# Merging the S5 input-row transposes and the short-kernel products of the layer-0 MLP phase into one set of matmuls, with a combined C/identity operand and a new PSUM layout

A Trainium2 kernel in raw Bass, reviewed for correctness before it was run.

## The reference

~~~python
import math
import jax, jax.numpy as jnp
from jax import lax
import numpy as np
D_MODEL = 2048
BATCH = 1
SEQ = 256
DEPTH = 2
CHUNK = 64
EPS = 1e-6
D_MIX = D_MODEL
D_LRU = D_MIX // 2
LRU_BLOCKS = 16
LRU_BLOCK = D_LRU // LRU_BLOCKS
CONV_WIDTH = 4
LRU_C = 8.0
HEAD_DIM = 64
N_Q_HEADS = (D_MIX - D_LRU) // HEAD_DIM
N_KV_HEADS = 2
Q_PER_KV = N_Q_HEADS // N_KV_HEADS
Q_DIM = N_Q_HEADS * HEAD_DIM
KV_DIM = N_KV_HEADS * HEAD_DIM
IN_COLS = 2 * D_LRU + Q_DIM + 2 * KV_DIM
WINDOW = 128
WINDOW_CHUNKS = WINDOW // CHUNK
S5_GROUP = 16
S5_GROUPS = D_MODEL // S5_GROUP
S5_STATE = 64
D_FF = 4 * D_MODEL
N_EVEN = (DEPTH + 1) // 2
N_ODD = DEPTH // 2
NEG_INF = -1e30
kernel_name = "hybrid_rglru_swa_sink_s5_trunk"
def rmsnorm(x, g):
    xf = x.astype(jnp.float32)
    y = xf * lax.rsqrt(jnp.mean(xf * xf, axis=-1, keepdims=True) + EPS) * g.astype(jnp.float32)
    return y.astype(x.dtype)
def _linear_combine(c1, c2):
    a1, b1 = c1
    a2, b2 = c2
    return a1 * a2, a2 * b1 + b2
def causal_depthwise_conv(x, w, b):
    L = x.shape[1]
    xp = jnp.pad(x, ((0, 0), (CONV_WIDTH - 1, 0), (0, 0)))
    y = b + xp[:, 0:L] * w[0]
    for k in range(1, CONV_WIDTH):
        y = y + xp[:, k:k + L] * w[k]
    return y
def rg_lru(x, w_a, b_a, w_x, b_x, lam):
    B_, L, _ = x.shape
    xf = x.astype(jnp.float32)
    xb = xf.reshape(B_, L, LRU_BLOCKS, LRU_BLOCK)
    r = jax.nn.sigmoid(jnp.einsum('blhi,hij->blhj', xb, w_a.astype(jnp.float32)).reshape(B_, L, D_LRU)
                       + b_a.astype(jnp.float32))
    i = jax.nn.sigmoid(jnp.einsum('blhi,hij->blhj', xb, w_x.astype(jnp.float32)).reshape(B_, L, D_LRU)
                       + b_x.astype(jnp.float32))
    log_a = -LRU_C * r * jax.nn.softplus(-lam.astype(jnp.float32))
    a = jnp.exp(log_a)
    u = jnp.sqrt(-jnp.expm1(2.0 * log_a)) * (i * xf)
    _, h = lax.associative_scan(_linear_combine, (a, u), axis=1)
    return h
def swa_sink_attention(q, k, v, q_gain, k_gain, sinks):
    B_, L = q.shape[:2]
    n_chunks = L // CHUNK
    q = rmsnorm(q.astype(jnp.float32), q_gain)
    k = rmsnorm(k.astype(jnp.float32), k_gain)
    v = v.astype(jnp.float32)
    qc = q.reshape(B_, n_chunks, CHUNK, N_KV_HEADS, Q_PER_KV, HEAD_DIM)
    def band(t):
        t = t.reshape(B_, n_chunks, CHUNK, N_KV_HEADS, HEAD_DIM)
        tp = jnp.pad(t, ((0, 0), (WINDOW_CHUNKS - 1, 0), (0, 0), (0, 0), (0, 0)))
        return jnp.concatenate([tp[:, s:s + n_chunks] for s in range(WINDOW_CHUNKS)], axis=2)
    kb, vb = band(k), band(v)
    chunk_idx = jnp.arange(n_chunks)[:, None]
    key_slot = jnp.arange(WINDOW_CHUNKS * CHUNK)[None, :] // CHUNK
    valid = chunk_idx >= (WINDOW_CHUNKS - 1 - key_slot)
    scores = jnp.einsum('bnqkgd,bnjkd->bnkgqj', qc, kb) * (HEAD_DIM ** -0.5)
    scores = jnp.where(valid[None, :, None, None, None, :], scores, NEG_INF)
    sink = sinks.astype(jnp.float32).reshape(N_KV_HEADS, Q_PER_KV)[None, None, :, :, None, None]
    m = jnp.maximum(jnp.max(scores, axis=-1, keepdims=True), sink)
    p = jnp.exp(scores - m)
    denom = jnp.sum(p, axis=-1, keepdims=True) + jnp.exp(sink - m)
    o = jnp.einsum('bnkgqj,bnjkd->bnqkgd', p / denom, vb)
    return o.reshape(B_, L, Q_DIM)
def s5_grouped(u, lam_re, lam_im, log_step, b_re, b_im, c_re, c_im, d_skip):
    B_, L, _ = u.shape
    uf = u.astype(jnp.float32).reshape(B_, L, S5_GROUPS, S5_GROUP)
    lam = lax.complex(lam_re.astype(jnp.float32), lam_im.astype(jnp.float32))
    step = jnp.exp(log_step.astype(jnp.float32))[:, None]
    lam_bar = jnp.exp(lam * step)
    b = lax.complex(b_re.astype(jnp.float32), b_im.astype(jnp.float32))
    b_bar = ((lam_bar - 1.0) / lam)[:, :, None] * b
    bu = jnp.einsum('blgh,gph->blgp', uf.astype(jnp.complex64), b_bar)
    a = jnp.broadcast_to(lam_bar, bu.shape)
    _, h = lax.associative_scan(_linear_combine, (a, bu), axis=1)
    c = lax.complex(c_re.astype(jnp.float32), c_im.astype(jnp.float32))
    y = jnp.real(jnp.einsum('blgp,ghp->blgh', h, c)) \
        + d_skip.astype(jnp.float32).reshape(S5_GROUPS, S5_GROUP) * uf
    return y.reshape(B_, L, D_MODEL)
def setup_inputs(seed: int = 0) -> dict:
    key = jax.random.key(seed)
    ks = jax.random.split(key, 32)
    f32 = jnp.float32
    nrm = lambda k, shape, s: jax.random.normal(k, shape, f32) * s
    x = jax.random.normal(ks[0], (BATCH, SEQ, D_MODEL), f32)
    mix_norm_e = 1.0 + nrm(ks[1], (N_EVEN, D_MODEL), 0.02)
    w_in_e = nrm(ks[2], (N_EVEN, D_MODEL, IN_COLS), D_MODEL ** -0.5)
    conv_w = nrm(ks[3], (N_EVEN, CONV_WIDTH, D_LRU), CONV_WIDTH ** -0.5)
    conv_b = nrm(ks[4], (N_EVEN, D_LRU), 0.01)
    lru_wa = nrm(ks[5], (N_EVEN, LRU_BLOCKS, LRU_BLOCK, LRU_BLOCK), LRU_BLOCK ** -0.5)
    lru_ba = nrm(ks[6], (N_EVEN, D_LRU), 0.01)
    lru_wx = nrm(ks[7], (N_EVEN, LRU_BLOCKS, LRU_BLOCK, LRU_BLOCK), LRU_BLOCK ** -0.5)
    lru_bx = nrm(ks[8], (N_EVEN, D_LRU), 0.01)
    a_pow = jax.random.uniform(ks[9], (N_EVEN, D_LRU), f32, 0.9, 0.999)
    s = a_pow ** (1.0 / LRU_C)
    lru_lambda = jnp.log(s) - jnp.log1p(-s)
    q_gain = 1.0 + nrm(ks[10], (N_EVEN, HEAD_DIM), 0.02)
    k_gain = 1.0 + nrm(ks[11], (N_EVEN, HEAD_DIM), 0.02)
    sinks = nrm(ks[12], (N_EVEN, N_Q_HEADS), 0.5)
    w_out_e = nrm(ks[13], (N_EVEN, D_MIX, D_MODEL), D_MIX ** -0.5)
    mix_norm_o = 1.0 + nrm(ks[14], (N_ODD, D_MODEL), 0.02)
    n_idx = jnp.broadcast_to(jnp.arange(S5_STATE, dtype=f32), (N_ODD, S5_GROUPS, S5_STATE))
    s5_lam_re = -0.5 + nrm(ks[15], (N_ODD, S5_GROUPS, S5_STATE), 0.01)
    s5_lam_im = jnp.pi * n_idx + nrm(ks[16], (N_ODD, S5_GROUPS, S5_STATE), 0.01)
    s5_log_step = jax.random.uniform(ks[17], (N_ODD, S5_GROUPS), f32, math.log(1e-3), math.log(1e-1))
    s5_b_re = nrm(ks[18], (N_ODD, S5_GROUPS, S5_STATE, S5_GROUP), (2 * S5_GROUP) ** -0.5)
    s5_b_im = nrm(ks[19], (N_ODD, S5_GROUPS, S5_STATE, S5_GROUP), (2 * S5_GROUP) ** -0.5)
    s5_c_re = nrm(ks[20], (N_ODD, S5_GROUPS, S5_GROUP, S5_STATE), 0.5)
    s5_c_im = nrm(ks[21], (N_ODD, S5_GROUPS, S5_GROUP, S5_STATE), 0.5)
    s5_d = nrm(ks[22], (N_ODD, D_MODEL), 1.0)
    w_glu = nrm(ks[23], (N_ODD, D_MODEL, 2 * D_MODEL), D_MODEL ** -0.5)
    ffn_norm = 1.0 + nrm(ks[24], (DEPTH, D_MODEL), 0.02)
    w_up = nrm(ks[25], (DEPTH, D_MODEL, D_FF), D_MODEL ** -0.5)
    w_down = nrm(ks[26], (DEPTH, D_FF, D_MODEL), D_FF ** -0.5)
    return {"x": x, "mix_norm_e": mix_norm_e, "w_in_e": w_in_e, "conv_w": conv_w, "conv_b": conv_b,
            "lru_wa": lru_wa, "lru_ba": lru_ba, "lru_wx": lru_wx, "lru_bx": lru_bx,
            "lru_lambda": lru_lambda, "q_gain": q_gain, "k_gain": k_gain, "sinks": sinks,
            "w_out_e": w_out_e, "mix_norm_o": mix_norm_o, "s5_lam_re": s5_lam_re,
            "s5_lam_im": s5_lam_im, "s5_log_step": s5_log_step, "s5_b_re": s5_b_re,
            "s5_b_im": s5_b_im, "s5_c_re": s5_c_re, "s5_c_im": s5_c_im, "s5_d": s5_d,
            "w_glu": w_glu, "ffn_norm": ffn_norm, "w_up": w_up, "w_down": w_down}
def reference(x, mix_norm_e, w_in_e, conv_w, conv_b, lru_wa, lru_ba, lru_wx, lru_bx, lru_lambda,
              q_gain, k_gain, sinks, w_out_e, mix_norm_o, s5_lam_re, s5_lam_im, s5_log_step,
              s5_b_re, s5_b_im, s5_c_re, s5_c_im, s5_d, w_glu, ffn_norm, w_up, w_down):
    B_, L, _ = x.shape
    split_at = [D_LRU, 2 * D_LRU, 2 * D_LRU + Q_DIM, 2 * D_LRU + Q_DIM + KV_DIM]
    for layer in range(DEPTH):
        j = layer // 2
        if layer % 2 == 0:
            h = rmsnorm(x, mix_norm_e[j])
            proj = h @ w_in_e[j]
            x_br, gate_br, q, k, v = jnp.split(proj, split_at, axis=-1)
            x_br = causal_depthwise_conv(x_br, conv_w[j], conv_b[j])
            y_lru = rg_lru(x_br, lru_wa[j], lru_ba[j], lru_wx[j], lru_bx[j], lru_lambda[j]) \
                * jax.nn.gelu(gate_br.astype(jnp.float32))
            y_att = swa_sink_attention(q.reshape(B_, L, N_Q_HEADS, HEAD_DIM),
                                       k.reshape(B_, L, N_KV_HEADS, HEAD_DIM),
                                       v.reshape(B_, L, N_KV_HEADS, HEAD_DIM),
                                       q_gain[j], k_gain[j], sinks[j])
            mixed = jnp.concatenate([y_lru, y_att], axis=-1).astype(x.dtype)
            x = x + mixed @ w_out_e[j]
        else:
            h = rmsnorm(x, mix_norm_o[j])
            y = s5_grouped(h, s5_lam_re[j], s5_lam_im[j], s5_log_step[j], s5_b_re[j], s5_b_im[j],
                           s5_c_re[j], s5_c_im[j], s5_d[j])
            g = jax.nn.gelu(y).astype(x.dtype) @ w_glu[j]
            val, gate = jnp.split(g, 2, axis=-1)
            x = x + val * jax.nn.sigmoid(gate)
        h = rmsnorm(x, ffn_norm[layer])
        x = x + jnp.square(jax.nn.relu(h @ w_up[layer])) @ w_down[layer]
    return x
_drawn_inputs = setup_inputs
def setup_inputs(seed=0):
    import zlib
    import numpy as np
    out = dict(_drawn_inputs(seed))
    spreads = {}
    factors = {'mix_norm_e': 6.058,
     'conv_b': 8.342,
     'lru_ba': 48.781,
     'lru_bx': 46.082,
     'q_gain': 8.0,
     'k_gain': 8.0,
     'sinks': 8.0,
     'mix_norm_o': 184.435,
     's5_lam_re': 200.0,
     'ffn_norm': 8.0}
    for name, (base, spread) in spreads.items():
        noise = np.random.default_rng([zlib.crc32(name.encode()), seed]).standard_normal(out[name].shape)
        drawn = base * np.exp(spread * noise) if base else spread * noise
        out[name] = __import__('jax').numpy.asarray(drawn.astype(out[name].dtype))
    for name, factor in factors.items():
        out[name] = (out[name] * factor).astype(out[name].dtype)
    return out
~~~

## The kernel before

This version passed the check below.

Parts that the change does not touch are left out, as marked.

~~~python
from contextlib import ExitStack, contextmanager
import math
import concourse.bass as bass
from concourse import mybir
F32 = mybir.dt.float32
F32R = mybir.dt.float32r
ACT = mybir.ActivationFunctionType
ALU = mybir.AluOpType
AX = mybir.AxisListType
P = 128
D = 2048
L = 256
KC = D // P
EPS = 1e-6
DL = D // 2
LC = DL // P
NKV = 2
NH = 2 * LC + NKV
HD = 64
CH = 64
NCH = L // CH
QKV0 = 2 * DL
LRU_C = 8.0
FF = 4 * D
QTR = FF // D
UK = 4
NU = KC // UK
TW = 2 * P
NT = 64
TPC = 4
SH = 16
CT = 4
NC4 = L // CT
NSLOT = 5
S_IN, S_OUT, S_DIR, S_COS, S_SIN, S_ALL = 0, 512, 1024, 1280, 1536, 2048
TWO_PI_INV = 1.0 / (2.0 * math.pi)
MAGIC = 1.5 * 2.0 ** 23
PI_HI = 6.28125
PI_MID = 0.0019350051879882812
PI_LO = 2.0 * math.pi - PI_HI - PI_MID
PI_CLAMP = 3.1415925
P_Q = 0
P_KV = P_Q + 4
P_XB = P_KV + 1
P_GT = P_XB + 4
P_OUT = P_GT + 4
P_MLP0 = P_OUT + 8
P_GLU = P_MLP0 + 16 * QTR
P_MLP1 = P_GLU + 16
SLOT_SUM, SLOT_ROOT, SLOT_INV, SLOT_WIDE, SLOT_Q = 1, 2, 3, 4, 5
# ... lines 51 to 53 left out
N_PCOL = 120
C_BA, C_BX, C_LAM, C_QG, C_KG = 0, 8, 16, 24, 25
N_PCOL2 = 26
N_PAR = 20
# ... lines 58 to 75 left out
def trips(eng, n, *per_trip):
    entry = [t.value for t, _ in per_trip]
    seen = [t.seen for t, _ in per_trip]
    with eng.Fori(0, n) as i:
        for (t, k), at in zip(per_trip, entry):
            t.start, t.count = at + i * k, 0
# ... lines 82 to 86 left out
def trunk_kernel(nc, x, mix_norm_e, w_in_e, conv_w, conv_b, lru_wa, lru_ba, lru_wx, lru_bx, lru_lambda,
                 q_gain, k_gain, sinks, w_out_e, mix_norm_o, s5_lam_re, s5_lam_im, s5_log_step,
                 s5_b_re, s5_b_im, s5_c_re, s5_c_im, s5_d, w_glu, ffn_norm, w_up, w_down, out):
    w_in, w_out, w_gl = w_in_e[0], w_out_e[0], w_glu[0]
    ctx = ExitStack()
    with ctx:
        def sb(name, shape, dt=F32, on=ctx):
            return on.enter_context(nc.sbuf_tensor(name, shape, dt))
        def sem(name):
            return ctx.enter_context(nc.semaphore(name))
        par_d = nc.dram_tensor("s5_params", (KC, P, S_ALL), F32, kind="Internal").ap()
        u_d = nc.dram_tensor("s5_u", (KC, P, L), F32, kind="Internal").ap()
        y_d = nc.dram_tensor("s5_y_d", (KC, P, L), F32, kind="Internal").ap()
        xT = sb("xT", [P, KC, L])
        with ExitStack() as o:
            slot = sb("slot", [P, NSLOT - 1, S_ALL], on=o)
        A1 = sb("A1", [P, KC, 2 * L], F32R)
        with ExitStack() as o:
            xc = sb("xc", [P, LC, L], on=o)
            lr = sb("lr", [P, LC, L], on=o)
# ... lines 107 to 111 left out
        A2 = sb("A2", [P, KC, 2 * L], F32R)
        raw = sb("raw", [P, NU, UK, TW])
        Wh = sb("Wh", [P, NU, UK, TW], F32R)
        Wl = sb("Wl", [P, NU, UK, TW], F32R)
        with ExitStack() as o:
            xin = sb("xin", [P, 2, D], on=o)
        with ExitStack() as o:
            bc = sb("bc", [P, 2, 2, KC * HD], on=o)
            lamp = sb("lamp", [P, 2, NT, CT], on=o)
            ep = sb("ep", [P, 2, NT, CT], on=o)
            t4 = sb("t4", [P, 4, TPC, SH, CT], on=o)
            bp = sb("bp", [P, 2, 2, TPC, SH, CT], on=o)
            ct = sb("ct", [P, 2, 2, TPC, SH], on=o)
            stg = sb("stg", [P, 2, S_ALL], on=o)
            kx = sb("kx", [P, KC, TPC * SH], on=o)
            kd1 = sb("kd1", [P, 2, TPC, SH], on=o)
        with ExitStack() as o:
            us = sb("us", [P, KC, TPC, NC4], on=o)
            us2 = sb("us2", [P, 4, TPC, NC4], on=o)
            ab = sb("ab", [P, 2, 2, TPC, 2, NC4], on=o)
            zb = sb("zb", [P, 2, TPC, 2, NC4], on=o)
            pp = sb("pp", [P, 2, 2, TPC, 2, NC4 + 1], on=o)
            yb = sb("yb", [P, 2, TPC, NC4], on=o)
            yt = sb("yt", [P, 3, L], on=o)
            uc = sb("uc", [P, 2, 2, CT, NC4], on=o)
            rss = sb("rss", [P, NC4], on=o)
        with ExitStack() as o:
            lt = sb("lt", [P, LC, L], on=o)
        qT = sb("qT", [P, LC, L])
        kvT = sb("kvT", [P, 2, L])
        with ExitStack() as o:
            li = sb("li", [P, LC, L], on=o)
        xb = sb("xb", [P, LC, L + 3])
        gT = sb("gT", [P, LC, L])
        wax = sb("wax", [P, 2, LC, P])
        with ExitStack() as o:
            la = sb("la", [P, LC, L], on=o)
        pb = sb("pb", [P, 2, NCH, P])
        pt = sb("pt", [P, 2, NCH, P])
        kd = sb("kd", [P, NKV, L])
        vw = sb("vw", [P, 3, P])
        rsel = sb("rsel", [NH, NH, HD])
        cross = sb("cross", [P, 2, 2, L])
        sq = sb("sq", [P, 2, L])
        ss = sb("ss", [P, 2, L])
        rs = sb("rs", [P, L])
        nv = sb("nv", [P, L])
        nw = sb("nw", [P, L])
        xsq = sb("xsq", [P, 2])
        slot_last = sb("slot_last", [P, S_ALL])
        ident = sb("ident", [P, P])
        ones = sb("ones", [P, P])
        hsel = sb("hsel", [P, 34])
        pcol = sb("pcol", [P, N_PCOL])
        pcol2 = sb("pcol2", [P, N_PCOL2])
        lcol = sb("lcol", [P, 2, NT])
        scol = sb("scol", [P, NT + LC])
        rot1 = sb("rot1", [P, 2, NT])
        rot4 = sb("rot4", [P, 2, NT])
        rho = sb("rho", [P, NT])
        rho4 = sb("rho4", [P, NT])
        lam = sb("lam", [P, 2, NT])
        coef = sb("coef", [P, 2, NT])
        dcol = sb("dcol", [P, NT])
        idm = sb("idm", [P, SH])
        jm = sb("jm", [P, CT])
        ls = sb("ls", [P, 6, LC])
        am = sb("am", [P, 2, 6, NCH])
        ps = ctx.enter_context(nc.psum_tensor("ps", [P, 4, 512], F32))
        px = ctx.enter_context(nc.psum_tensor("px", [P, 4, 512], F32))
# ... lines 182 to 246 left out
        scored = sem("scored")
        maxed = sem("maxed")
        expd = sem("expd")
        probs = sem("probs")
        p_t = sem("p_t")
        p_copied = sem("p_copied")
        att_o = sem("att_o")
        d_zero = sem("d_zero")
        d_loaded = sem("d_loaded")
        ct_mm = sem("ct_mm")
        ct_ready = sem("ct_ready")
        bp_ready = sem("bp_ready")
        win_mm = sem("win_mm")
        win_ready = sem("win_ready")
        kd1_ready = sem("kd1_ready")
        k_mm = sem("k_mm")
        kx_ready = sem("kx_ready")
        wout_ready = sem("wout_ready")
        uc_ready = sem("uc_ready")
        pp_zero = sem("pp_zero")
        rss_ready = sem("rss_ready")
        us_ready = sem("us_ready")
        s5_v = sem("s5_v")
        s5_rot = sem("s5_rot")
        s5_z = sem("s5_z")
# ... lines 272 to 277 left out
        zeroed = sem("zeroed")
        out_t = sem("out_t")
        out_c = sem("out_c")
        block = ctx.enter_context(nc.Block())
        braw = bc[:, 0].rearrange("p k (j h) -> p k j h", h=SH)
        craw = bc[:, 1].rearrange("p k (c n) -> p k c n", c=KC)
        kshift = bc.rearrange("p w k (c n) -> p (w k) c n", c=KC)
        kdir = stg.rearrange("p b (c n) -> p (b c) n", n=TPC * HD)
        identg = ident.rearrange("p (t g h) -> p g t h", t=TPC, g=2)
        def steps_of(c):
            return slice(TPC * c, TPC * c + TPC)
        def win_bank():
            return px[:, 0, :]
        def ct_bank():
            return px[:, 2, 0:2 * HD].rearrange("p (k n) -> p k n", k=2)
        def k_bank():
            return px[:, 1, 0:HD].rearrange("p (t h) -> p t h", t=TPC)
        def v_bank():
            return px[:, 0, :].rearrange("p (t k n) -> p t k n", t=TPC, k=2)
        def y_bank():
            return px[:, 2, 0:L].rearrange("p (t n) -> p t n", t=TPC)
        def rho_bank():
            return px[:, 1, :].rearrange("p (t k n) -> p t k n", t=TPC, k=2)
        def g_bank():
            return px[:, 3, :].rearrange("p (t k n) -> p t k n", t=TPC, k=2)
        def glu_unit(u):
            s, h = divmod(u, 2)
            return s, (P_GLU + h) % 2
        def slot_of(c):
            return slot[:, c % NSLOT, :] if c % NSLOT < NSLOT - 1 else slot_last[:, :]
        def cos_of(c):
            return slot_of(c)[:, S_COS:S_SIN].rearrange("p (t n) -> p t n", t=TPC).unsqueeze(2)\
                .to_broadcast([P, TPC, 2, NC4])
        def sin_of(c):
            return slot_of(c)[:, S_SIN:S_ALL].rearrange("p (t k n) -> p t k n", t=TPC, k=2)
        root18 = pb[0:NH, 0].rearrange("p n q -> p (n q)")[:, 0:L]
        def squares_of(j, c):
            return pt[:, j % 2].rearrange("p n q -> p (n q)")[:, c * L:c * L + L]
        def wide_root(half):
            return px[:, half // 2, (half % 2) * L:(half % 2) * L + L]
        def out_before(j):
            return {6: range(5), 7: range(5, 6), 8: range(6, 8)}[j]
        def sum_bank(n):
            return px[:, 0 if n == 3 else 3, 0:L]
        def prepared_at(c):
            return 4 + 41 * c // 15
        def gain(col):
            return pcol[:, bass.ds(col, 1)]
        def double_pairs(eng, n_pairs, body, *per_pair, first=0, last=0):
            for j in range(first):
                body(j, j % 2)
            mid = (n_pairs - first - last) // 2
            if mid:
                with trips(eng, mid, *per_pair) as i:
                    body(i * 2 + first, 0)
                    body(i * 2 + (first + 1), 1)
# ... lines 334 to 433 left out
        def _(pe):
            mm = nc.tensor.matmul
            pe.wait_ge(consts, 1)
            pe.wait_ge(gain_loaded, 16)
            nc.tensor.transpose(px[:, 3, 0:KC], prow[0:KC, :], ident[0:KC, 0:KC]).then_inc(gain_t, 1)
            def channels_major(i):
                pe.wait_ge(x_loaded[i // 2], 16)
# ... lines 441 to 493 left out
            def channel_sum(n):
                pe.wait_ge(squared, 8 * n)
                mm(sum_bank(n), ones[:, :], ss[:, 0], start=True, stop=False)
                mm(sum_bank(n), ones[:, :], ss[:, 1], start=False, stop=True).then_inc(rms_sum, 1)
            def phase(g0, n, A, **ready):
                def body(j, d):
# ... lines 500 to 588 left out
            def gates(c):
# ... lines 590 to 595 left out
                for k in range(2):
                    last = mm(px[:, c % 2, k * L:k * L + L], wax[:, k, c, :], xc[:, c, :], start=True, stop=True)
                last.then_inc(gates_mm, 1)
            def beside(n):
# ... lines 600 to 613 left out
                i, odd = divmod(n - ATT0, 2)
                if not odd and 0 <= i < LC:
                    scores(i)
                if not odd and 0 <= i - 2 < LC:
                    transpose_probs(i - 2)
                if odd and 0 <= i - 2 < LC:
                    weigh_values(i - 2)
                if 0 <= n - GATE0 < LC:
                    gates(n - GATE0)
            for g in range(P_XB, P_OUT):
                pair(g, g % 2, A1, beside=lambda s: beside((g - P_XB) * NU + s))
            pair(P_OUT, P_OUT % 2, A2, turn=2, ready=a2_ready, base=0, per_unit=4)
            double_pairs(pe, 7, lambda j, d: pair(j + (P_OUT + 1), (P_OUT + 1 + d) % 2, A2, turn=2), last=1)
            def s5_c_columns(c):
                if c == 0:
                    pe.wait_ge(bc_loaded, 64)
                if c >= 1:
                    pe.wait_ge(ct_ready, c)
                for k in range(2):
                    for g in range(2):
                        last = mm(ct_bank()[64 * g:64 * g + 64, k, :], craw[:, k, c, :], identg[:, g], start=True, stop=True)
                last.then_inc(ct_mm, 1)
            def s5_b_rows(c):
                pe.wait_ge(bp_ready, c + 1)
                if c >= 1:
                    pe.wait_ge(win_ready, c)
                for t in range(TPC):
                    for k in range(2):
                        for g in range(2):
                            own = slice(64 * g, 64 * g + 64)
                            n = (2 * t + k) * HD
                            last = mm(win_bank()[own, n:n + HD], bp[own, c % 2, k, t].rearrange("p h j -> p (h j)"),
                                      ident[own, own], start=True, stop=True)
                last.then_inc(win_mm, 1)
            def s5_kernels(c):
                pe.wait_ge(ct_ready, c + 1)
                if c >= 1:
                    pe.wait_ge(kx_ready, c)
                for t in range(TPC):
                    for k in range(2):
                        for g in range(2):
                            own = slice(64 * g, 64 * g + 64)
                            last = mm(k_bank()[own, t, :], bp[own, c % 2, k, t].rearrange("p h j -> p (h j)"),
                                      ct[own, c % 2, k, t, :], start=(k == 0), stop=(k == 1))
                last.then_inc(k_mm, 1)
            def prepare(n):
                for c in range(KC):
                    if n == prepared_at(c):
                        s5_c_columns(c)
                        s5_b_rows(c)
                    if n == prepared_at(c) + 1:
                        s5_kernels(c)
            def mlp(g0, a1_at, a1_unit, a2_at, norm, last_hook=None, hook=None):
                def up(j, d, q=0, quarter0=True):
                    pair(q * 16 + j + g0, (g0 + d) % 2, A1, a1_ready, a1_at, a1_unit)
                    if quarter0 and isinstance(j, int) and j == 0:
                        channel_sum(norm)
                def down(j, d, q=0):
                    pair(q * 16 + j + (g0 + 8), (g0 + d) % 2, A2, a2_ready, q * 8 + a2_at, 2)
                if hook:
                    for q in range(QTR - 1):
                        for j in range(8):
                            up(j, j % 2, q, q == 0)
                            hook(q * 16 + j)
# ... lines 678 to 680 left out
                else:
                    double_pairs(pe, 8, up, first=2)
                    double_pairs(pe, 8, down)
                    with pe.Fori(1, QTR - 1) as q:
                        double_pairs(pe, 8, lambda j, d: up(j, d, q, False))
                        double_pairs(pe, 8, lambda j, d: down(j, d, q))
                double_pairs(pe, 8, lambda j, d: up(j, d, QTR - 1, False))
                def last_down(j, d):
                    if last_hook and isinstance(j, int):
                        last_hook(j)
                    down(j, d, QTR - 1)
                double_pairs(pe, 8, last_down, last=2 if last_hook else 0)
            mlp(P_MLP0, 8, 2, 16, 2, hook=prepare)
            def s5_in(c):
# ... lines 695 to 698 left out
                for t in range(TPC):
                    for k in range(2):
                        for g in range(2):
                            own = slice(64 * g, 64 * g + 64)
                            n = S_IN + (2 * t + k) * HD
                            last = mm(v_bank()[own, t, k, :], slot_of(c)[own, n:n + HD], us2[own, c % 4, t, :],
                                      start=True, stop=True)
                last.then_inc(s5_v, 1)
            def s5_out(c):
# ... lines 708 to 775 left out
        def _(act):
# ... lines 777 to 785 left out
            def split(g, s):
                act.wait_ge(landed[s], (g + 1) * 16)
                if not (isinstance(g, int) and g == 0):
                    act.wait_ge(unit_done, (g - 1) * NU + (s + 1))
                fn(Wh[:, s], raw[:, s], ACT.Copy).then_inc(hi_split, 1)
            def cross_terms(d):
                fn(cross[:, d], ps[:, 2 * d:2 * d + 2, L:2 * L], ACT.Copy).then_inc(crossed, 1)
            def pair(g, d, nxt=True, before=None, beside=None):
                if nxt:
                    for s in range(NU):
# ... lines 796 to 813 left out
            for i in range(KC // 2):
                act.wait_ge(xt_done, i + 1)
                src = px[:, i % 3, :].rearrange("p (c t) -> p c t", c=2)
                fn(xT[:, 2 * i:2 * i + 2, :], src, ACT.Copy).then_inc(x_copied, 1)
                for c in range(2):
                    last = fn(A1[:, 2 * i + c, 0:L], src[:, c], ACT.Copy, scale=gain(G_MIX0 + 2 * i + c))
# ... lines 820 to 873 left out
            def beside(n):
# ... lines 875 to 895 left out
                if n == GATE0 + LC + 1:
                    for c in range(LC):
                        fn(lr[:, c], lr[:, c], ACT.Exp, scale=ls[:, 5, c:c + 1]).then_inc(lru_a, 1)
            for g in range(P_XB, P_OUT):
                pair(g, g % 2, beside=lambda s: beside((g - P_XB) * NU + s))
# ... lines 901 to 913 left out
            def store_frames(j):
                for i in out_before(j):
                    act.wait_ge(out_t, i + 1)
                    fn(xin.rearrange("p a (i d) -> p a i d", i=8)[:, :, i, :],
                       px[:, i % 2, :].rearrange("p (a d) -> p a d", a=2), ACT.Copy).then_inc(out_c, 1)
            def mlp(g0, final, hook=None, last_hook=None):
                def up(j, d, q=0, quarter0=True, beside=None):
                    pair(q * 16 + j + g0, (g0 + d) % 2, beside=beside,
                         before=rms if quarter0 and isinstance(j, int) and j == 0 else None)
                    hid.wait(act)
                    c = (g0 + d) % 2
                    hi.inc(fn(A2[:, bass.ds(j * 2, 2), 0:L], cross[:, c], ACT.Copy))
                def down(j, d, q=0, nxt=True, beside=None):
                    pair(q * 16 + j + (g0 + 8), (g0 + d) % 2, nxt=nxt, beside=beside)
                if hook:
# ... lines 929 to 933 left out
                else:
                    double_pairs(act, 8, up, (hi, 2), (hid, 2), first=2)
                    double_pairs(act, 8, down)
                    with trips(act, QTR - 2, (hi, 8), (hid, 8)) as q:
                        double_pairs(act, 8, lambda j, d: up(j, d, q + 1, False), (hi, 2), (hid, 2))
                        double_pairs(act, 8, lambda j, d: down(j, d, q + 1))
# ... lines 940 to 945 left out
                else:
                    def last_down(j, d):
                        if isinstance(j, int):
                            store_frames(j)
                        down(j, d, QTR - 1, nxt=not (isinstance(j, int) and j == 7))
                    double_pairs(act, 8, last_down, last=2)
                    store_frames(8)
            def s5_c_columns(c):
                act.wait_ge(ct_mm, c + 1)
                if c >= 2:
                    act.wait_ge(wout_ready, c - 1)
                    act.wait_ge(k_mm, c - 1)
                fn(ct[:, c % 2, 0].rearrange("p t h -> p (t h)"), ct_bank()[:, 0], ACT.Copy)
                fn(ct[:, c % 2, 1].rearrange("p t h -> p (t h)"), ct_bank()[:, 1], ACT.Copy, scale=-1.0)\
                    .then_inc(ct_ready, 1)
            def s5_b_rows(c):
                act.wait_ge(win_mm, c + 1)
                if c >= 2:
                    act.wait_ge(stg_stored[c % 2], 16 * (c // 2))
                fn(stg[:, c % 2, S_IN:S_OUT], win_bank(), ACT.Copy).then_inc(win_ready, 1)
            def prepare(n, s):
                for c in range(KC):
                    if n == prepared_at(c) + 1 and s == 1:
                        s5_c_columns(c)
                        s5_b_rows(c)
            def scaled_input(j, s):
                if j >= 1 and s == 2:
                    i, b = j - 1, (j - 1) % 2
                    xf.wait(act)
                    if i == 0:
                        act.wait_ge(kd_stored, 16)
                    if i >= 2:
                        act.wait_ge(u_stored[b], 16 * (i // 2))
                    for k in range(2):
                        last = fn(uc[:, b, k], xT[:, 2 * i + k, :].rearrange("p (n j) -> p j n", j=CT), ACT.Copy,
                                  scale=gain(G_MIX1 + 2 * i + k))
                    last.then_inc(uc_ready, 1)
                    act.wait_ge(uc_ready, i + 1)
# ... lines 984 to 986 left out
            def s5_decay(c):
                if c == 0:
                    fn(rho_bank()[:, :, :, 0], ones[:, 0:2 * TPC].rearrange("p (t k) -> p t k", t=TPC), ACT.Copy, scale=0.0)
                else:
                    act.wait_ge(s5_g, c)
                fn(rho_bank()[:, :, :, 1:NC4],
                   rho4[:, steps_of(c)].unsqueeze(2).unsqueeze(3).to_broadcast([P, TPC, 2, NC4 - 1]), ACT.Copy)\
                    .then_inc(s5_rho, 1)
            def s5_gelu(c):
# ... lines 996 to 999 left out
            def s5_high(c):
                act.wait_ge(y_loaded[c % 3], 16 * (c // 3 + 1))
                fn(A2[:, c, 0:L], yt[:, c % 3, :], ACT.Copy).then_inc(s5_hi, 1)
            rms()
            act.preload_act_table(ACT.Gelu_apprx_tanh)
# ... lines 1005 to 1045 left out
        def _(dve):
# ... lines 1047 to 1100 left out
            rs2 = rs[:, :].unsqueeze(1).to_broadcast([P, 2, L])
            def pair(g, d, nxt=True, before=None, beside=None, dest=None):
                if nxt:
                    for s in range(NU):
# ... lines 1105 to 1128 left out
            W = [s5w[:, k, :] for k in range(20)]
# ... lines 1130 to 1133 left out
            S = [ls[:, k, :] for k in range(6)]
# ... lines 1135 to 1226 left out
            for half in range(2):
                ts(sq[:, half, 0:P], ident[:, :], xsq[:, half:half + 1], None, ALU.mult).then_inc(squared, 4)
            split(2, 0)
            split(2, 1)
# ... lines 1231 to 1267 left out
            def beside(n):
# ... lines 1269 to 1272 left out
                if n == SLOT_SUM:
                    dve.wait_ge(qk_sum, 5)
                    ts(nv[0:NH, :], px[0:NH, 3, L:2 * L], 1.0 / HD, EPS, ALU.mult, ALU.add).then_inc(qk_var, 1)
                    dve.wait_ge(v_t, 1)
                    nc.vector.tensor_copy(vw[:, :, :], px[:, 2, 0:3 * P].rearrange("p (w n) -> p w n", w=3))\
# ... lines 1278 to 1339 left out
            def mlp(g0, final, hook=None):
                def up(j, d, q=0, quarter0=True, beside=None):
                    c = (g0 + d) % 2
                    pair(q * 16 + j + g0, c, beside=beside,
                         before=rms if quarter0 and isinstance(j, int) and j == 0 else None)
                    link(tt(cross[:, c], cross[:, c], rs2, ALU.mult))
                    stt(cross[:, c], cross[:, c], 0.0, cross[:, c], ALU.max, ALU.mult).then_inc(hid_ready, 1)
                    hi.wait(dve)
                    k = bass.ds(j * 2, 2)
                    tt(A2[:, k, L:2 * L], cross[:, c], A2[:, k, 0:L].bitcast(F32), ALU.subtract).then_inc(a2_ready, 1)
                def down(j, d, q=0, nxt=True, beside=None):
                    c = (g0 + d) % 2
                    pair(q * 16 + j + (g0 + 8), c, nxt=nxt, beside=beside)
# ... lines 1353 to 1359 left out
                else:
                    double_pairs(dve, 8, up, (hi, 2), (seq, 2), first=2)
                    double_pairs(dve, 8, down)
                    with trips(dve, QTR - 2, (hi, 8), (seq, 8)) as q:
                        double_pairs(dve, 8, lambda j, d: up(j, d, q + 1, False), (hi, 2), (seq, 2))
                        double_pairs(dve, 8, lambda j, d: down(j, d, q + 1))
                double_pairs(dve, 8, lambda j, d: up(j, d, QTR - 1, False), (hi, 2), (seq, 2))
                double_pairs(dve, 8, lambda j, d: down(j, d, QTR - 1,
                                                       nxt=not (final and isinstance(j, int) and j == 7)), last=2)
            def prepare(n, s):
                for c in range(KC):
                    if n == prepared_at(c) + 2 and s == 1:
                        dve.wait_ge(k_mm, c + 1)
                        dve.wait_ge(kd1_ready, c + 1)
                        tt(kx[:, c].rearrange("p (t h) -> p t h", t=TPC), k_bank(), kd1[:, c % 2], ALU.add).then_inc(kx_ready, 1)
            mlp(P_MLP0, False, prepare)
            rms()
            for j in range(CT):
                frames = rs.rearrange("p (n j) -> p j n", j=CT)[:, j]
                if j == 0:
                    link(ts(rss[:, :], frames, jm[:, 0:1], None, ALU.mult))
                else:
                    last = stt(rss[:, :], frames, jm[:, j:j + 1], rss[:, :], ALU.mult, ALU.add)
                    if j < CT - 1:
                        link(last)
            last.then_inc(rss_ready, 1)
            def s5_rotate(c):
# ... lines 1387 to 1435 left out
        def _(pool):
# ... lines 1437 to 1464 left out
            for col, src in ((C_QG, q_gain), (C_KG, k_gain)):
                for h in range(2):
                    pool.dma_start(prow2[col:col + 1, h * HD:h * HD + HD], src).then_inc(par_loaded, 16)
            pool.dma_start(lrow[0:NT, :], s5_lam_re[0].rearrange("(j g) p -> j (g p)", g=2)).then_inc(par_loaded, 16)
            pool.dma_start(lrow[NT:P, :], s5_lam_im[0].rearrange("(j g) p -> j (g p)", g=2)).then_inc(par_loaded, 16)
            pool.dma_start(srow[0:1, 0:2 * NT], s5_log_step).then_inc(par_loaded, 16)
            pool.dma_start(srow[0:1, 2 * NT:], sinks).then_inc(par_loaded, 16)
            nc.gpsimd.memset(wax[:, :, :, :], 0.0).then_inc(zeroed, 1)
            nc.gpsimd.tensor_copy(rsel[:, :, :], ident[0:NH, 0:NH].unsqueeze(2).to_broadcast([NH, NH, HD]))\
                .then_inc(zeroed, 1)
# ... lines 1475 to 1495 left out
            def norm_squares(count, skip):
                pool.wait_ge(rms_sum, count - 1)
                xf.skip(skip)
                zero_squares()
                with trips(pool, KC // 2, (xf, 1), (seq, 1), (sqd, 1)) as i:
                    xf.wait(pool)
                    add_squares(xT[:, bass.ds(i * 2, 2), :])
            pool.wait_ge(a2_ready, KC)
            nc.gpsimd.memset(dcol[:, :], 0.0).then_inc(d_zero, 1)
            for k, s5_b in enumerate((s5_b_re, s5_b_im)):
                pool.dma_start(braw[:, k], s5_b[0].rearrange("(j g) p h -> (g p) j h", g=2)).then_inc(bc_loaded, 16)
            for k, s5_c in enumerate((s5_c_re, s5_c_im)):
                pool.dma_start(craw[:, k], s5_c[0].rearrange("g h p -> (g h) p").rearrange("(c p) n -> p c n", p=P))\
                    .then_inc(bc_loaded, 16)
            pool.wait_ge(d_zero, 1)
            pool.dma_start(dcol[CT - 1::CT, :], s5_d[0].rearrange("(t q) -> q t", q=2 * SH), allow_slow_non_contiguous=True)\
                .then_inc(d_loaded, 16)
            nc.gpsimd.memset(stg[:, :, S_DIR:S_COS], 0.0).then_inc(d_zero, 1)
            norm_squares(2, 0)
            def product(out_re, out_im, a, b):
# ... lines 1516 to 1522 left out
            def power(i):
                return [lamp[:, k, :, i - 1] for k in range(2)]
            def weight(j):
                return [ep[:, k, :, j] for k in range(2)]
            pool.wait_ge(s5_small, 1)
            for k in range(2):
                link(nc.gpsimd.tensor_copy(power(1)[k], lam[:, k, :]))
                link(nc.gpsimd.tensor_copy(weight(CT - 1)[k], coef[:, k, :]))
            product(*power(2), power(1), power(1))
            product(*power(3), power(2), power(1))
            product(*power(4), power(2), power(2))
            for i in range(1, CT):
                product(*weight(CT - 1 - i), weight(CT - 1), power(i))
            pool.wait_ge(bc_loaded, 64)
            pool.wait_ge(d_loaded, 16)
            def b_powers(c):
                if c >= 2:
                    pool.wait_ge(win_mm, c - 1)
                    pool.wait_ge(k_mm, c - 1)
                braws = [braw[:, k, steps_of(c)].unsqueeze(3).to_broadcast([P, TPC, SH, CT]) for k in range(2)]
                weights = [ep[:, k, steps_of(c)].unsqueeze(2).to_broadcast([P, TPC, SH, CT]) for k in range(2)]
                link(tt(t4[:, 0], braws[0], weights[0], ALU.mult))
                link(tt(t4[:, 1], braws[1], weights[1], ALU.mult))
                link(tt(t4[:, 2], braws[0], weights[1], ALU.mult))
                link(tt(t4[:, 3], braws[1], weights[0], ALU.mult))
                tt(bp[:, c % 2, 0], t4[:, 0], t4[:, 1], ALU.subtract)
                tt(bp[:, c % 2, 1], t4[:, 2], t4[:, 3], ALU.add).then_inc(bp_ready, 1)
                if c >= 2:
                    pool.wait_ge(kx_ready, c - 1)
                tt(kd1[:, c % 2], idm[:, :].unsqueeze(1).to_broadcast([P, TPC, SH]),
                   dcol[:, steps_of(c)].unsqueeze(2).to_broadcast([P, TPC, SH]), ALU.mult).then_inc(kd1_ready, 1)
            def turns(c):
                if c >= 2:
                    pool.wait_ge(stg_stored[c % 2], 16 * (c // 2))
                cos = stg[:, c % 2, S_COS:S_SIN].rearrange("p (t n) -> p t n", t=TPC)
                sin = stg[:, c % 2, S_SIN:S_ALL].rearrange("p (t k n) -> p t k n", t=TPC, k=2)
                half = t4.rearrange("p w t h j -> p w (t h j)")
                tmp = [half[:, w, 0:TPC * NC4 // 2].rearrange("p (t n) -> p t n", t=TPC) for w in range(4)]
                tt_copy = nc.gpsimd.tensor_copy
                tt_copy(cos[:, :, 0], rot4[:, 0, steps_of(c)])
                link(tt_copy(sin[:, :, 0, 0], rot4[:, 1, steps_of(c)]))
                n = 1
                while n < NC4:
                    c0, s0 = cos[:, :, 0:n], sin[:, :, 0, 0:n]
                    ct_, st_ = [v[:, :, n - 1:n].to_broadcast([P, TPC, n]) for v in (cos, sin[:, :, 0])]
                    link(tt(tmp[0][:, :, 0:n], c0, ct_, ALU.mult))
                    link(tt(tmp[1][:, :, 0:n], s0, st_, ALU.mult))
                    link(tt(tmp[2][:, :, 0:n], s0, ct_, ALU.mult))
                    link(tt(tmp[3][:, :, 0:n], c0, st_, ALU.mult))
                    tt(cos[:, :, n:2 * n], tmp[0][:, :, 0:n], tmp[1][:, :, 0:n], ALU.subtract)
                    link(tt(sin[:, :, 0, n:2 * n], tmp[2][:, :, 0:n], tmp[3][:, :, 0:n], ALU.add))
                    n *= 2
                link(nc.gpsimd.tensor_scalar(sin[:, :, 1], sin[:, :, 0], -1.0, None, ALU.mult))
            def c_powers(c):
                pool.wait_ge(ct_ready, c + 1)
                pool.wait_ge(bp_ready, min(c + 2, KC))
                cs = [ct[:, c % 2, k].unsqueeze(3).to_broadcast([P, TPC, SH, CT]) for k in range(2)]
                ls_ = [lamp[:, k, steps_of(c)].unsqueeze(2).to_broadcast([P, TPC, SH, CT]) for k in range(2)]
                to = stg[:, c % 2, S_OUT:S_DIR].rearrange("p (t k h i) -> p t k h i", t=TPC, k=2, i=CT)
                link(tt(t4[:, 0], cs[0], ls_[0], ALU.mult))
                link(tt(t4[:, 1], cs[1], ls_[1], ALU.mult))
                link(tt(t4[:, 2], cs[1], ls_[0], ALU.mult))
                link(tt(t4[:, 3], cs[0], ls_[1], ALU.mult))
                tt(to[:, :, 0], t4[:, 0], t4[:, 1], ALU.add)
                tt(to[:, :, 1], t4[:, 2], t4[:, 3], ALU.subtract).then_inc(wout_ready, 1)
            def store(c):
                pool.wait_ge(win_ready, c + 1)
                pool.wait_ge(wout_ready, c + 1)
                pool.dma_start(par_d[c], stg[:, c % 2, :]).then_inc(stg_stored[c % 2], 16)
            b_powers(0)
            for c in range(KC):
                turns(c)
                if c + 1 < KC:
                    b_powers(c + 1)
                c_powers(c)
                store(c)
            pool.wait_ge(ct_mm, KC)
            nc.gpsimd.memset(kshift, 0.0).then_inc(d_zero, 1)
            pool.wait_ge(d_zero, 3)
            pool.wait_ge(kx_ready, KC)
            for i in range(CT):
                for j in range(i + 1):
                    pool.dma_start(kshift[j::CT, i], kx[CT - 1 - i + j::CT]).then_inc(kd_shifted, 16)
            for b in range(2):
                pool.wait_ge(stg_stored[b], 16 * (KC // 2))
            pool.wait_ge(kd_shifted, 16 * 10)
            for i in range(CT):
                last = nc.gpsimd.tensor_copy(kdir.rearrange("p c (n i) -> p i c n", i=CT)[:, i], kshift[:, i])
            link(last)
            pool.dma_start(par_d[:, :, S_DIR:S_COS].rearrange("c p n -> p c n"), kdir).then_inc(kd_stored, 16)
            pool.wait_ge(kd_stored, 16)
            nc.gpsimd.memset(pp[:, :, :, :, :, 0:1], 0.0).then_inc(pp_zero, 1)
            def input_rows(i):
                b = i % 2
# ... lines 1617 to 1631 left out
            def s5_input(c):
# ... lines 1633 to 1635 left out
                pool.wait_ge(u_loaded[i % 2], 16 * (i // 2 + 1))
                tt(us2[:, c % 4], us[:, c], rss[:, :].unsqueeze(1).to_broadcast([P, TPC, NC4]), ALU.mult).then_inc(us_ready, 1)
            def s5_turned(c):
                pool.wait_ge(s5_rot, c + 1)
# ... lines 1640 to 1657 left out
_INS = ["x", "mix_norm_e", "w_in_e", "conv_w", "conv_b", "lru_wa", "lru_ba", "lru_wx", "lru_bx", "lru_lambda",
        "q_gain", "k_gain", "sinks", "w_out_e", "mix_norm_o", "s5_lam_re", "s5_lam_im", "s5_log_step",
        "s5_b_re", "s5_b_im", "s5_c_re", "s5_c_im", "s5_d", "w_glu", "ffn_norm", "w_up", "w_down"]
_OUTS = [((1, L, D), "float32")]
def kernel(**inputs):
# ... lines 1663 to 1668 left out
    for name in _INS:
        a = _np.ascontiguousarray(inputs[name])
        arrays[f"in_{name}_dram"] = a
        args.append(nc.dram_tensor(f"in_{name}_dram", a.shape, _mybir.dt.from_np(a.dtype), kind="ExternalInput").ap())
    for i, (shape, dtype) in enumerate(_OUTS):
        dt = _mybir.dt.from_np(_np.dtype(dtype))
        args.append(nc.dram_tensor(f"out_{i}_dram", shape, dt, kind="ExternalOutput").ap())
# ... lines 1676 to 1680 left out
~~~

## The change

During the first MLP, the kernel prepares the S5 parameters for each of sixteen channel chunks. The change makes one matmul per step, part and half do two jobs. Its moving operand `cti` holds the real C columns, a 64x64 identity and the negated imaginary C columns side by side, so each product yields both the transposed B rows and one half of the convolution kernel. The Vector engine adds the two kernel halves and the diagonal, the Scalar engine copies the rows out one pair later, and each store to DRAM moves behind the next chunk's `turns`.

~~~diff
--- before.py
+++ after.py
@@ -120,9 +120,8 @@
             lamp = sb("lamp", [P, 2, NT, CT], on=o)
             ep = sb("ep", [P, 2, NT, CT], on=o)
             t4 = sb("t4", [P, 4, TPC, SH, CT], on=o)
             bp = sb("bp", [P, 2, 2, TPC, SH, CT], on=o)
-            ct = sb("ct", [P, 2, 2, TPC, SH], on=o)
             stg = sb("stg", [P, 2, S_ALL], on=o)
             kx = sb("kx", [P, KC, TPC * SH], on=o)
             kd1 = sb("kd1", [P, 2, TPC, SH], on=o)
         with ExitStack() as o:
@@ -157,8 +156,10 @@
         rs = sb("rs", [P, L])
         nv = sb("nv", [P, L])
         nw = sb("nw", [P, L])
         xsq = sb("xsq", [P, 2])
+        with ExitStack() as o:
+            cti = sb("cti", [P, 2, TPC, HD + 2 * SH], on=o)
         slot_last = sb("slot_last", [P, S_ALL])
         ident = sb("ident", [P, P])
         ones = sb("ones", [P, P])
         hsel = sb("hsel", [P, 34])
@@ -255,9 +256,9 @@
         d_loaded = sem("d_loaded")
         ct_mm = sem("ct_mm")
         ct_ready = sem("ct_ready")
         bp_ready = sem("bp_ready")
-        win_mm = sem("win_mm")
+        cti_ident = sem("cti_ident")
         win_ready = sem("win_ready")
         kd1_ready = sem("kd1_ready")
         k_mm = sem("k_mm")
         kx_ready = sem("kx_ready")
@@ -286,13 +287,13 @@
         identg = ident.rearrange("p (t g h) -> p g t h", t=TPC, g=2)
         def steps_of(c):
             return slice(TPC * c, TPC * c + TPC)
         def win_bank():
-            return px[:, 0, :]
+            return px[:, 0:2, 0:4 * (HD + SH)].rearrange("p b (t n) -> p b t n", t=2)
         def ct_bank():
             return px[:, 2, 0:2 * HD].rearrange("p (k n) -> p k n", k=2)
-        def k_bank():
-            return px[:, 1, 0:HD].rearrange("p (t h) -> p t h", t=TPC)
+        def ct_of(c, k):
+            return cti[:, c % 2, :, k * (HD + SH):k * (HD + SH) + SH]
         def v_bank():
             return px[:, 0, :].rearrange("p (t k n) -> p t k n", t=TPC, k=2)
         def y_bank():
             return px[:, 2, 0:L].rearrange("p (t n) -> p t n", t=TPC)
@@ -632,38 +633,31 @@
                 for k in range(2):
                     for g in range(2):
                         last = mm(ct_bank()[64 * g:64 * g + 64, k, :], craw[:, k, c, :], identg[:, g], start=True, stop=True)
                 last.then_inc(ct_mm, 1)
-            def s5_b_rows(c):
+            def s5_rows_and_kernels(c):
                 pe.wait_ge(bp_ready, c + 1)
+                pe.wait_ge(ct_ready, c + 1)
+                if c == 0:
+                    pe.wait_ge(cti_ident, 2)
                 if c >= 1:
                     pe.wait_ge(win_ready, c)
-                for t in range(TPC):
-                    for k in range(2):
-                        for g in range(2):
-                            own = slice(64 * g, 64 * g + 64)
-                            n = (2 * t + k) * HD
-                            last = mm(win_bank()[own, n:n + HD], bp[own, c % 2, k, t].rearrange("p h j -> p (h j)"),
-                                      ident[own, own], start=True, stop=True)
-                last.then_inc(win_mm, 1)
-            def s5_kernels(c):
-                pe.wait_ge(ct_ready, c + 1)
-                if c >= 1:
                     pe.wait_ge(kx_ready, c)
                 for t in range(TPC):
                     for k in range(2):
                         for g in range(2):
                             own = slice(64 * g, 64 * g + 64)
-                            last = mm(k_bank()[own, t, :], bp[own, c % 2, k, t].rearrange("p h j -> p (h j)"),
-                                      ct[own, c % 2, k, t, :], start=(k == 0), stop=(k == 1))
+                            n = k * (HD + SH)
+                            last = mm(win_bank()[own, t // 2, t % 2, n:n + HD + SH],
+                                      bp[own, c % 2, k, t].rearrange("p h j -> p (h j)"),
+                                      cti[own, c % 2, t, k * SH:k * SH + HD + SH], start=True, stop=True)
                 last.then_inc(k_mm, 1)
             def prepare(n):
                 for c in range(KC):
                     if n == prepared_at(c):
                         s5_c_columns(c)
-                        s5_b_rows(c)
                     if n == prepared_at(c) + 1:
-                        s5_kernels(c)
+                        s5_rows_and_kernels(c)
             def mlp(g0, a1_at, a1_unit, a2_at, norm, last_hook=None, hook=None):
                 def up(j, d, q=0, quarter0=True):
                     pair(q * 16 + j + g0, (g0 + d) % 2, A1, a1_ready, a1_at, a1_unit)
                     if quarter0 and isinstance(j, int) and j == 0:
@@ -954,20 +948,22 @@
                 act.wait_ge(ct_mm, c + 1)
                 if c >= 2:
                     act.wait_ge(wout_ready, c - 1)
                     act.wait_ge(k_mm, c - 1)
-                fn(ct[:, c % 2, 0].rearrange("p t h -> p (t h)"), ct_bank()[:, 0], ACT.Copy)
-                fn(ct[:, c % 2, 1].rearrange("p t h -> p (t h)"), ct_bank()[:, 1], ACT.Copy, scale=-1.0)\
-                    .then_inc(ct_ready, 1)
+                for k, sign in enumerate((1.0, -1.0)):
+                    last = fn(ct_of(c, k), ct_bank()[:, k].rearrange("p (t h) -> p t h", t=TPC), ACT.Copy, scale=sign)
+                last.then_inc(ct_ready, 1)
             def s5_b_rows(c):
-                act.wait_ge(win_mm, c + 1)
+                act.wait_ge(k_mm, c + 1)
                 if c >= 2:
                     act.wait_ge(stg_stored[c % 2], 16 * (c // 2))
-                fn(stg[:, c % 2, S_IN:S_OUT], win_bank(), ACT.Copy).then_inc(win_ready, 1)
+                fn(stg[:, c % 2, S_IN:S_OUT].rearrange("p (b t n) -> p b t n", b=2, t=2),
+                   win_bank()[:, :, :, SH:SH + 2 * HD], ACT.Copy).then_inc(win_ready, 1)
             def prepare(n, s):
                 for c in range(KC):
                     if n == prepared_at(c) + 1 and s == 1:
                         s5_c_columns(c)
+                    if n == prepared_at(c) + 2 and s == 1:
                         s5_b_rows(c)
             def scaled_input(j, s):
                 if j >= 1 and s == 2:
                     i, b = j - 1, (j - 1) % 2
@@ -1370,9 +1366,12 @@
                 for c in range(KC):
                     if n == prepared_at(c) + 2 and s == 1:
                         dve.wait_ge(k_mm, c + 1)
                         dve.wait_ge(kd1_ready, c + 1)
-                        tt(kx[:, c].rearrange("p (t h) -> p t h", t=TPC), k_bank(), kd1[:, c % 2], ALU.add).then_inc(kx_ready, 1)
+                        to = kx[:, c].rearrange("p (b t h) -> p b t h", b=2, t=2)
+                        diagonal = kd1[:, c % 2].rearrange("p (b t) h -> p b t h", b=2)
+                        link(tt(to, win_bank()[:, :, :, 0:SH], diagonal, ALU.add))
+                        tt(to, win_bank()[:, :, :, SH + 2 * HD:2 * SH + 2 * HD], to, ALU.add).then_inc(kx_ready, 1)
             mlp(P_MLP0, False, prepare)
             rms()
             for j in range(CT):
                 frames = rs.rearrange("p (n j) -> p j n", j=CT)[:, j]
@@ -1536,9 +1535,8 @@
             pool.wait_ge(bc_loaded, 64)
             pool.wait_ge(d_loaded, 16)
             def b_powers(c):
                 if c >= 2:
-                    pool.wait_ge(win_mm, c - 1)
                     pool.wait_ge(k_mm, c - 1)
                 braws = [braw[:, k, steps_of(c)].unsqueeze(3).to_broadcast([P, TPC, SH, CT]) for k in range(2)]
                 weights = [ep[:, k, steps_of(c)].unsqueeze(2).to_broadcast([P, TPC, SH, CT]) for k in range(2)]
                 link(tt(t4[:, 0], braws[0], weights[0], ALU.mult))
@@ -1575,9 +1573,9 @@
                 link(nc.gpsimd.tensor_scalar(sin[:, :, 1], sin[:, :, 0], -1.0, None, ALU.mult))
             def c_powers(c):
                 pool.wait_ge(ct_ready, c + 1)
                 pool.wait_ge(bp_ready, min(c + 2, KC))
-                cs = [ct[:, c % 2, k].unsqueeze(3).to_broadcast([P, TPC, SH, CT]) for k in range(2)]
+                cs = [ct_of(c, k).unsqueeze(3).to_broadcast([P, TPC, SH, CT]) for k in range(2)]
                 ls_ = [lamp[:, k, steps_of(c)].unsqueeze(2).to_broadcast([P, TPC, SH, CT]) for k in range(2)]
                 to = stg[:, c % 2, S_OUT:S_DIR].rearrange("p (t k h i) -> p t k h i", t=TPC, k=2, i=CT)
                 link(tt(t4[:, 0], cs[0], ls_[0], ALU.mult))
                 link(tt(t4[:, 1], cs[1], ls_[1], ALU.mult))
@@ -1588,15 +1586,21 @@
             def store(c):
                 pool.wait_ge(win_ready, c + 1)
                 pool.wait_ge(wout_ready, c + 1)
                 pool.dma_start(par_d[c], stg[:, c % 2, :]).then_inc(stg_stored[c % 2], 16)
+            for g in range(2):
+                own = slice(64 * g, 64 * g + 64)
+                nc.gpsimd.tensor_copy(cti[own, :, :, SH:SH + HD].rearrange("p b t n -> p (b t) n"),
+                                      ident[own, own].unsqueeze(1).to_broadcast([64, 2 * TPC, HD])).then_inc(cti_ident, 1)
             b_powers(0)
             for c in range(KC):
                 turns(c)
+                if c >= 1:
+                    store(c - 1)
                 if c + 1 < KC:
                     b_powers(c + 1)
                 c_powers(c)
-                store(c)
+            store(KC - 1)
             pool.wait_ge(ct_mm, KC)
             nc.gpsimd.memset(kshift, 0.0).then_inc(d_zero, 1)
             pool.wait_ge(d_zero, 3)
             pool.wait_ge(kx_ready, KC)
~~~

## The check

The check is the build for the chip, then a run in the instruction-level simulator with its race detector on. The run must end, and the outputs must be finite and agree with the reference within bounds. The ways it can end:

A. it passes
B. a data race: two accesses to the same memory (SBUF, PSUM or DRAM) that nothing orders, a PSUM bank conflict among them
C. a semaphore race: a wait that different increments can meet, or an increment or clear that is not ordered with a wait and can change what the wait sees
D. deadlock or hang: instructions wait on each other for ever, whether the build finds the cycle, the simulator stops, or the run times out
E. NaN or inf turns up in an output or on the way
F. wrong values: finite, but they differ from the reference by more than the check allows
G. a read of memory that was never written or still holds another tile's data, or an access out of bounds
H. the build refuses the kernel: no space, an operand or instruction that the hardware rules do not allow, or a check of the builder such as low-precision accumulation
I. the chip stops the program with an error

## The review, before the run

**Layout of the merged product.** A `cti` row is 96 columns: C real 0:16, identity 16:80, C imaginary 80:96. For k=0 the matmul reads 0:80 and writes 0:80, which is kernel half then rows. For k=1 it reads 16:96 and writes 80:160, which is rows then kernel half. The rows therefore sit at 16:144 and the kernel halves at 0:16 and 144:160, exactly the slices that ScalarE and VectorE take. Two steps fill 320 of a bank's 512 columns. Every group is `start=True, stop=True`, so clearing written-bits loses no partial sum.

**Uninitialised reads.** The identity is written for both buffers and both halves, and PE waits `cti_ident` for 2. ScalarE fills both C parts before `ct_ready`. This is safe.

**Schedule.** `prepared_at` gives 4, 6, 9, 12, 14 … 42, 45, with gaps of at least 2. The last `prepared_at(15) + 2` is 47, the final hooked pair if the omitted down loop numbers its pairs 8 to 15 of each quarter. No ScalarE slot gets both `s5_c_columns` and `s5_b_rows`.

**Deadlock.** PE at chunk c needs `bp_ready` c+1, `ct_ready` c+1, `win_ready` c and `kx_ready` c. The last two come from pair `prepared_at(c-1) + 2`, which is no later than `prepared_at(c)`, and PE waits after pair `prepared_at(c) + 1`. In Pool, `store(c - 1)` needs `win_ready` c, which needs only chunk c-1 work. `b_powers(c + 1)` behind it is not needed for that. No cycle was found.

**Store counts.** `turns(c)` waits `stg_stored[c % 2]` for 16*(c//2). `store(c-2)` was issued in iteration c-1, so the count is met. `store(KC - 1)` runs after the loop, giving 128 per parity.

**`t4` reuse.** `turns(c)` now follows `c_powers(c-1)` without the `wout_ready` wait that the old `store` supplied. Its `link(tt_copy(sin...))` waits on a later Pool instruction before the first temporary is written. The passing code already relies on in-order Pool completion in the same way.

**SBUF aliases.** Removing `ct` moves `stg`, `kx` and `kd1` down by 1024 bytes. `uc` still overlaps `kx` and `kd1`, and waits `kd_stored`. `zb` and the first column of `pp` are written by Pool after that wait, and `rss` no longer overlaps this group. `cti` (3072 bytes) shares memory with `slot_last` (8192 bytes). A full load of `par_d[4]` already needs `kd_stored`, which follows PE's last `cti` read through `k_mm` and `kx_ready`, and Pool's own `cti` reads in `c_powers` through `link`; that load is in omitted lines.

**Numerics.** Adding two separate products replaces PSUM accumulation. The in-place second add is guarded by `link`.

**PSUM banks, the least trusted place.** Before, ScalarE read rows from bank 0 and VectorE read kernels from bank 1. Now both banks hold both results. ScalarE waits `act.wait_ge(k_mm, c + 1)` and reads `win_bank()[:, :, :, SH:SH + 2 * HD]`. VectorE waits the same `k_mm` and reads `win_bank()[:, :, :, 0:SH]`, then the other half.

Both run at `n == prepared_at(c) + 2 and s == 1`. Both touch banks 0 and 1 on all 128 partitions. VectorE does not wait `win_ready`, and ScalarE does not wait `kx_ready`. PE waits for both, but only before the next chunk's write.

The Trainium skill's PSUM page says two engines on one bank and quadrant at once collide, even when both only read and their columns are disjoint. The columns here are disjoint, so an ordinary overlap test sees nothing, while a bank rule does.

Two things could save it. The omitted body of ScalarE's `pair` might run `beside(1)` before the split whose `hi_split` VectorE waits on. The detector might also ignore read against read. No visible line closes this. Elsewhere in the visible code, two readers of one bank are chained, as `crossed` appears to do for the pair sums.

Chances: A 35, B 53, C 1, D 3, E 1, F 3, G 1, H 2, I 1.

Forecast: B

## The result

The version failed with a data race.

~~~text
RaceCondition: Serialization hazard (Pool instruction with Q7 core 0 reading SBUF partitions 64-79 then Pool instruction with Q7 core 4 reading SBUF partitions 64-79): the earlier instruction is Pool instruction #132 and engine Pool is only synchronized with Pool instructions through #130 when the current instruction issues; two Q7 cores both reading, or both writing, the same 16 SBUF partitions at the same time can corrupt data and hang the Pool engine (seen on trn2 hardware). Make the Pool engine wait for the earlier instruction's completion before it issues the current one.
Earlier instruction:
I-14906 :  PL TensorCopy out=[dt.float32@cti_set+49168:[[768, 64], [96, 8], [1, 64]]] in=[dt.float32@ident_set+8256:[[128, 64], [0, 8], [1, 64]]]  update:S[cti_ident]++1
Current instruction:
I-14907 :  PL TensorTensor out=[dt.float32@t4_set:[[1024, 128], [1, 256]]] in=[dt.float32@bc_set:[[4096, 128], [1, 64], [0, 4]], dt.float32@ep_set:[[512, 128], [4, 4], [0, 16], [1, 4]]] op=AluOpType.mult  update:S[pool_seq]++1
~~~

## The repair

A later version passed the same check. Against the failing version:

~~~diff
--- before.py
+++ after.py
@@ -1358,20 +1358,20 @@
                     double_pairs(dve, 8, down)
                     with trips(dve, QTR - 2, (hi, 8), (seq, 8)) as q:
                         double_pairs(dve, 8, lambda j, d: up(j, d, q + 1, False), (hi, 2), (seq, 2))
                         double_pairs(dve, 8, lambda j, d: down(j, d, q + 1))
                 double_pairs(dve, 8, lambda j, d: up(j, d, QTR - 1, False), (hi, 2), (seq, 2))
                 double_pairs(dve, 8, lambda j, d: down(j, d, QTR - 1,
                                                        nxt=not (final and isinstance(j, int) and j == 7)), last=2)
             def prepare(n, s):
                 for c in range(KC):
-                    if n == prepared_at(c) + 2 and s == 1:
-                        dve.wait_ge(k_mm, c + 1)
+                    if n == prepared_at(c) + 2 and s == 2:
+                        dve.wait_ge(win_ready, c + 1)
                         dve.wait_ge(kd1_ready, c + 1)
                         to = kx[:, c].rearrange("p (b t h) -> p b t h", b=2, t=2)
                         diagonal = kd1[:, c % 2].rearrange("p (b t) h -> p b t h", b=2)
                         link(tt(to, win_bank()[:, :, :, 0:SH], diagonal, ALU.add))
                         tt(to, win_bank()[:, :, :, SH + 2 * HD:2 * SH + 2 * HD], to, ALU.add).then_inc(kx_ready, 1)
             mlp(P_MLP0, False, prepare)
             rms()
             for j in range(CT):
                 frames = rs.rearrange("p (n j) -> p j n", j=CT)[:, j]
@@ -1585,18 +1585,19 @@
                 tt(to[:, :, 1], t4[:, 2], t4[:, 3], ALU.subtract).then_inc(wout_ready, 1)
             def store(c):
                 pool.wait_ge(win_ready, c + 1)
                 pool.wait_ge(wout_ready, c + 1)
                 pool.dma_start(par_d[c], stg[:, c % 2, :]).then_inc(stg_stored[c % 2], 16)
             for g in range(2):
                 own = slice(64 * g, 64 * g + 64)
                 nc.gpsimd.tensor_copy(cti[own, :, :, SH:SH + HD].rearrange("p b t n -> p (b t) n"),
                                       ident[own, own].unsqueeze(1).to_broadcast([64, 2 * TPC, HD])).then_inc(cti_ident, 1)
+            pool.wait_ge(cti_ident, 2)
             b_powers(0)
             for c in range(KC):
                 turns(c)
                 if c >= 1:
                     store(c - 1)
                 if c + 1 < KC:
                     b_powers(c + 1)
                 c_powers(c)
             store(KC - 1)
~~~

## Which parts matter

Each of these was run through the same check:

- only the part of the repair at lines 1367 to 1368 (from `if n == prepared_at(c) + 2 and s == 1:`) of the failing version: failed with a data race, as before
- only the part of the repair at lines 1594 to 1594 (from `b_powers(0)`) of the failing version: failed with a data race ("PsumBankConflict: PSUM bank conflict (core 0): DVE READ(px) and the earlier Activation READ(px) both use PSUM bank 4, partitions 0-31, and nothing orders them: the earlier instruction is Activation instruction #312 and engine DVE is only synchronized with Activation instructions through #311. Two engines may not access one 2048-byte PSUM bank within the same 32-partition quadrant at the same time, reads included and whether or not their bytes overlap (here partitions 0-127 on Activation and 0-127 on DVE): the bank is one single-ported RAM per partition a")

## Why

**Two faults of the same class.** The change carries two independent unordered pairs. The run stopped at the first one, on Pool.

**The reported fault, on Pool.** The new loop before `b_powers(0)` issues two `nc.gpsimd.tensor_copy` instructions, one per half, each on 64 partitions through `own = slice(64 * g, 64 * g + 64)`. Their only signal is `cti_ident`, and only PE waits for it: `pe.wait_ge(cti_ident, 2)`.

The next Pool compute instruction is `link(tt(t4[:, 0], braws[0], weights[0], ALU.mult))` in `b_powers(0)`. For c=0 the branch `if c >= 2:` adds no wait. The waits on `bc_loaded` and `d_loaded` stand before the copies. Nothing on Pool therefore waits for the copies before that product.

The addresses identify the pair:
- A `cti` row is 2 * 4 * 96 = 768 elements, and 49168 = 64 * 768 + 16. The earlier instruction thus writes from partition 64, column 16.
- The source offset 8256 = 64 * 128 + 64 is `ident[64:, 64:]`. This is the g=1 copy.
- The current instruction has offset 0 in `t4`, `bc` and `ep`, which is the first product of `b_powers(0)`.

Here the checker counts Q7 cores from the first partition that each instruction reads. The g=1 copy starts at partition 64, so core 0 reads partitions 64-79. The product starts at partition 0 and covers 128, so core 4 reads 64-79. The two tensors differ, but the hazard is two cores on the same sixteen partitions. Pool was synchronised only through #130, and the copy is #132.

By the same count, the g=0 copy uses cores 0 to 3 on partitions 0-63, as the product does. It is not the offender.

**The second fault, in PSUM.** The merged layout puts rows and kernel halves in the same two `px` banks. ScalarE's `s5_b_rows` and VectorE's `prepare` both wait for `k_mm`, neither waits for the other's read of the same chunk, and both read those banks at `n == prepared_at(c) + 2 and s == 1`. The run with only the Pool wait added fails here: "DVE READ(px) and the earlier Activation READ(px) both use PSUM bank 4". That is the first bank of `px` if `ps` holds banks 0 to 3.

This conflict cannot come first. The product that meets the Pool hazard precedes the first `bp_ready`, and PE waits for `bp_ready` before the merged matmuls that `k_mm` reports.

**The repair.**
- `pool.wait_ge(cti_ident, 2)` before `b_powers(0)` makes Pool wait for both copies to complete. This is a real ordering, and it is what the message asks for.
- `dve.wait_ge(win_ready, c + 1)` puts VectorE's reads after ScalarE's row copy. That copy itself follows `k_mm`, so the matmuls stay ordered too. This is also a real cure.

The runs of the parts show both are needed. Lines 1367 to 1368 alone leave the data race as before, and line 1594 alone ends in the bank conflict.

**Not settled.** Nothing shows whether the move to `s == 2` is required or only avoids a stall. The wait and the move were never run apart. A wait for `win_ready` left at `s == 1` is not run.

## On a chip

Yes, it could do harm: the tool message says that two Q7 cores reading the same sixteen partitions can corrupt data and hang the Pool engine, and that this was seen on trn2 hardware. The second fault would matter too, since the Trainium skill's page "PSUM — Partial Sum Buffer" records an error and wrong data for two engines reading one bank and quadrant at once. Neither source shows that the timing of this kernel would make the accesses overlap on a given run.

## The review in hindsight

The letter was right, but the place named was the second fault. The PSUM step held up: both engines wait the same `k_mm`, read banks 0 and 1, and nothing chains them. The run with only the Pool wait confirms it.

The fault reported first was passed over: "The identity is written for both buffers and both halves, and PE waits `cti_ident` for 2. ... This is safe." That holds for uninitialised reads, which is what that paragraph asks; the next instruction on Pool itself was not checked anywhere. The remark that the code "relies on in-order Pool completion" was about the reuse of `t4`, which the passing repair leaves as it is, but it does not carry over to the copies. The Trainium skill's "GPSIMD Engine Reference" says that consecutive Pool instructions are no barrier between the Q7 cores.

The code showed the ingredients: `own` starts at partition 64 for g=1, the copies have no `link`, and `b_powers(0)` follows with no wait when c is 0. Nearby Pool products cover all 128 partitions and are mostly linked. That cores are counted from the start partition appears only in the tool message; the GPSIMD page gives each core fixed partitions.

## What to carry to other kernels

When a Pool instruction reads or writes from a partition other than 0, check what Pool issues before and after it, even if they share no tensor: the checker counts Q7 cores from the first partition read or written, and two cores both reading, or both writing, the same sixteen partitions need a wait or an explicit drain between them. A semaphore that another engine waits on does not by itself order Pool against Pool. When results that lay in separate PSUM banks are packed together, order every pair of reading engines that share a bank and quadrant as well, because disjoint columns do not help. After finding one unordered pair, keep looking, since the run stops at the first.
